# A change to a kernel

A Trainium2 kernel in Tile. Each change is traced through the code before it is run; then its result is given, and at the end why.

## The inputs

From the reference program:

~~~python
D_MODEL = 1024
BATCH = 1
SEQ = 256
DEPTH = 2
CTX_LEN = 256
GRID_W = 64
D_FF = 2816
GLA_HEADS = 4
GLA_DK = 128
GLA_DV = 256
GLA_KEY = GLA_HEADS * GLA_DK
GLA_VAL = GLA_HEADS * GLA_DV
GLA_GATE_RANK = 16
GLA_GATE_TEMP = 16.0
GLA_CHUNK = 64
CONV_WIDTH = 1024
MLA_HEADS = 8
MLA_Q_RANK = 512
MLA_KV_RANK = 256
MLA_NOPE = 128
MLA_ROPE = 64
MLA_V = 128
ATTN_BLOCK = 128
ROPE_THETA = 10000.0
N_BRANCH = 3
N_MOD = 9
LN_EPS = 1e-6
DEEPNORM_ALPHA = (2.0 * DEPTH) ** 0.25
DEEPNORM_BETA = (8.0 * DEPTH) ** -0.25
IN_SIZES = (GLA_KEY, GLA_KEY, GLA_VAL, GLA_VAL, GLA_GATE_RANK, GLA_GATE_RANK,
            CONV_WIDTH, CONV_WIDTH, CONV_WIDTH,
            MLA_Q_RANK, MLA_KV_RANK, MLA_ROPE,
            N_BRANCH * D_MODEL)
IN_WIDTH = GLA_KEY * 2 + GLA_VAL * 2 + GLA_GATE_RANK * 2 + CONV_WIDTH * 3 + MLA_Q_RANK + MLA_KV_RANK + MLA_ROPE + N_BRANCH * D_MODEL
kernel_name = "hybrid_gla_shortconv_mla_dit_trunk"
_drawn_inputs = setup_inputs
def setup_inputs(seed: int = 0) -> dict:
    key = jax.random.key(seed)
    ks = jax.random.split(key, 32)
    nrm = lambda k, shape, s: jax.random.normal(k, shape, jnp.float32) * s
    d = D_MODEL
    return {
        "x": nrm(ks[0], (BATCH, SEQ, d), 1.0),
        "c": nrm(ks[1], (BATCH, d), 1.0),
        "ctx": nrm(ks[2], (BATCH, CTX_LEN, d), 1.0),
        "c_ctx": nrm(ks[3], (d,), 1.0),
        "ada_w": nrm(ks[4], (DEPTH, d, N_MOD * d), d ** -0.5),
        "ada_b": nrm(ks[5], (DEPTH, N_MOD * d), 0.01),
        "ln_w": 1.0 + nrm(ks[6], (DEPTH, 3, d), 0.01),
        "ln_b": nrm(ks[7], (DEPTH, 3, d), 0.01),
        "ffn_w13": nrm(ks[8], (DEPTH, 2, d, 2 * D_FF), d ** -0.5),
        "ffn_w2": nrm(ks[9], (DEPTH, 2, D_FF, d), D_FF ** -0.5 * DEEPNORM_BETA),
        "w_in": nrm(ks[10], (DEPTH, d, IN_WIDTH), d ** -0.5),
        "b_gate": nrm(ks[11], (DEPTH, N_BRANCH * d), 0.01),
        "gla_decay_w": nrm(ks[12], (DEPTH, 2, GLA_GATE_RANK, GLA_KEY), GLA_GATE_RANK ** -0.5),
        "gla_decay_b": nrm(ks[13], (DEPTH, 2, GLA_KEY), 0.01),
        "gla_norm": 1.0 + nrm(ks[14], (DEPTH, GLA_VAL), 0.01),
        "gla_proj": nrm(ks[15], (DEPTH, GLA_VAL, d), GLA_VAL ** -0.5),
        "conv_w": nrm(ks[16], (DEPTH, 3, CONV_WIDTH), 3 ** -0.5),
        "conv_proj": nrm(ks[17], (DEPTH, CONV_WIDTH, d), CONV_WIDTH ** -0.5),
        "mla_q_norm": 1.0 + nrm(ks[18], (DEPTH, MLA_Q_RANK), 0.01),
        "mla_w_uq": nrm(ks[19], (DEPTH, MLA_Q_RANK, MLA_HEADS * (MLA_NOPE + MLA_ROPE)), MLA_Q_RANK ** -0.5),
        "mla_kv_norm": 1.0 + nrm(ks[20], (DEPTH, MLA_KV_RANK), 0.01),
        "mla_w_ukv": nrm(ks[21], (DEPTH, MLA_KV_RANK, MLA_HEADS * (MLA_NOPE + MLA_V)), MLA_KV_RANK ** -0.5),
        "mla_proj": nrm(ks[22], (DEPTH, MLA_HEADS * MLA_V, d), (MLA_HEADS * MLA_V) ** -0.5),
        "w_out": nrm(ks[23], (DEPTH, d, d), d ** -0.5 * DEEPNORM_BETA),
    }
def setup_inputs(seed=0):
    import zlib
    import numpy as np
    out = dict(_drawn_inputs(seed))
    spreads = {}
    factors = {'ada_b': 4.446,
     'b_gate': 8.0,
     'gla_decay_b': 8.0,
     'gla_norm': 8.0,
     'mla_q_norm': 8.0,
     'mla_w_uq': 2.723,
     'mla_kv_norm': 8.0}
    for name, (base, spread) in spreads.items():
        noise = np.random.default_rng([zlib.crc32(name.encode()), seed]).standard_normal(out[name].shape)
        drawn = base * np.exp(spread * noise) if base else spread * noise
        out[name] = jnp.asarray(drawn.astype(out[name].dtype))
    for name, factor in factors.items():
        out[name] = (out[name] * factor).astype(out[name].dtype)
    return out
~~~

## The kernel

This version passes the check below. Parts that the changes do not touch are left out, as marked.

~~~python
import math
from contextlib import ExitStack
import numpy as np
import concourse.bass as bass
import concourse.tile as tile
from concourse import mybir
F32 = mybir.dt.float32
F32R = mybir.dt.float32r
U32 = mybir.dt.uint32
AF = mybir.ActivationFunctionType
ALU = mybir.AluOpType
AX = mybir.AxisListType
PSUM = bass.MemoryType.PSUM
ET = mybir.EngineType
P = 128
D = 1024
DK = D // P
DFF = 2816
NFB = DFF // P
DEPTH = 2
EPS = 1e-6
ALPHA = (2.0 * DEPTH) ** 0.25
H = 4
HM = 8
C_Q, C_K, C_V, C_R, C_GLR = 0, 512, 1024, 2048, 3072
C_Z6, C_Z7, C_Z8, C_CQ, C_CKV, C_KR, C_ZG = 3104, 4128, 5152, 6176, 6688, 6944, 7008
X = slice(0, 256)
C = slice(256, 512)
# ... lines 29 to 31 left out
    same = (j // 64) == (i // 64)
# ... lines 33 to 65 left out
NCST = 10 * P + 513
class Null:
    def __getattr__(self, k):
        return self
    def __call__(self, *a, **kw):
        return self
    def __getitem__(self, i):
        return self
class Ref:
    def __init__(self, name, idx=()):
        self.name, self.idx = name, idx
    def __getitem__(self, i):
        return Ref(self.name, self.idx + (i,))
    def of(self, aps):
        ap = aps[self.name]
        for i in self.idx:
            ap = ap[i]
        return ap
NRAW, NSPL, NU, NT = 5, 3, 50, 9
AHEAD = 2
class Core:
    def __init__(self, ctx, tc, aps, plan=None):
# ... lines 88 to 97 left out
        pool = lambda name, bufs, **kw: ctx.enter_context(tc.tile_pool(name=name, bufs=bufs, **kw))
# ... lines 99 to 104 left out
    def nm(self, s):
        self.n += 1
        return f"{s}_{self.n}"
    def const(self, shape, name, dt=F32):
        return self.pc.tile(shape, dt, name=name, tag=name)
    def U(self, dt=F32, name="u"):
        return self.pu.tile([P, 512], dt, tag="u", name=self.nm(name))
    def T(self, dt=F32, name="t"):
        return self.pt.tile([P, 512], dt, tag="t", name=self.nm(name))
    def PS(self, name="ps"):
        return self.pp.tile([P, 512], F32, tag="ps", name=self.nm(name))
    def S(self, w, name="s", bufs=6):
        return self.pm.tile([P, w], F32, tag=f"{name}{w}", name=self.nm(name), bufs=bufs)
    def pairs(self, n, name):
        return [(self.U(F32R, name + "h"), self.U(F32R, name + "l")) for _ in range(n)]
    def w(self, pieces, kk, split=True):
        if self.dry:
            self.plan.append((pieces, kk, split))
            return (Null(), Null()) if split else Null()
        i = self.i
        self.i += 1
        self._ahead(i)
        t = self.spl.pop(i) if split else self.raws.pop(i)
        wd = sum(p[1] for p in self.plan[i][0])
        v = lambda a: a[:, :kk * wd].rearrange("p (k c) -> p k c", k=kk)
        return (v(t[0]), v(t[1])) if split else v(t)
    def _load_one(self, j):
        pieces, kk, split = self.plan[j]
        wd = sum(p[1] for p in pieces)
        t = self.pw.tile([P, 1024], F32, tag="raw", name=self.nm("raw"), bufs=NRAW)
        v = t[:, :kk * wd].rearrange("p (k c) -> p k c", k=kk)
        o = 0
        for ref, width in pieces:
            self.nc.sync.dma_start(v[:, :, o:o + width], ref.of(self.aps).rearrange("(k p) c -> p k c", p=P))
            o += width
        self.raws[j] = t
    def _split_one(self, j):
        nc = self.nc
        pieces, kk, split = self.plan[j]
        n = kk * sum(p[1] for p in pieces)
        raw = self.raws.pop(j)
        hi = self.pw.tile([P, 1024], F32R, tag="wh", name=self.nm("wh"))
        lo = self.pw.tile([P, 1024], F32R, tag="wl", name=self.nm("wl"))
        nc.scalar.activation(hi[:, :n], raw[:, :n], AF.Copy)
        nc.vector.tensor_tensor(lo[:, :n], raw[:, :n], hi[:, :n].bitcast(F32), op=ALU.subtract)
        self.spl[j] = (hi, lo)
    def _load(self):
        while self.nd < len(self.plan) and len(self.raws) < NRAW:
            if self.nd not in self.spl:
                self._load_one(self.nd)
            self.nd += 1
    def _ahead(self, i):
        self._load()
        end = i + AHEAD + 1 if self.cap is None else max(self.cap, i + 1)
        while self.ns < min(len(self.plan), end):
            if self.plan[self.ns][2] and self.ns not in self.spl:
                if self.ns not in self.raws:
                    break
                self._split_one(self.ns)
            self.ns += 1
            self._load()
    def early(self, n):
        if self.dry:
            return
        at = [j for j in range(self.i, len(self.plan)) if self.plan[j][2] and j not in self.spl][:n]
        for j in at:
            if j not in self.raws:
                self._load_one(j)
            self._split_one(j)
        self.cap = 0
    def hold(self, n):
        if not self.dry:
            self.cap = None if n is None else self.i + n
            if n is None:
                self._ahead(self.i - 1)
    def mm3(self, items, late):
        mm = self.nc.tensor.matmul
        for out, lhs, rhs, start, _ in items:
            mm(out, lhs[0], rhs[0], start=start, stop=False)
            mm(out, lhs[late], rhs[1 - late], start=False, stop=False)
        for out, lhs, rhs, _, stop in items:
            mm(out, lhs[1 - late], rhs[late], start=False, stop=stop)
    def split(self, hi, lo, src, scale=None):
        nc = self.nc
        if scale is None:
            nc.scalar.activation(hi, src, AF.Copy)
            nc.vector.tensor_tensor(lo, src, hi.bitcast(F32), op=ALU.subtract)
        else:
            nc.scalar.activation(hi, src, AF.Copy, scale=scale)
            nc.vector.scalar_tensor_tensor(lo, src, scale, hi.bitcast(F32), op0=ALU.mult, op1=ALU.subtract)
    def fm(self, tiles, act, parts, group=1):
        i = 0
        whole = [slice(parts[0].start, parts[-1].stop)]
        while i < len(tiles):
            n = group if i == 0 else 1
            if n > 1:
                self.hold(n)
            ws = [(self.w(t[0], len(t[1])), t) for t in tiles[i:i + n]]
            for part in (parts if n > 1 else whole):
                for (wh, wl), (_, ks, outs, nk, tp) in ws:
                    if n > 1 and part not in tp:
                        continue
                    self.mm3([(o[:m, part], (wh[:, kk, c0:c0 + m], wl[:, kk, c0:c0 + m]),
                               (act[k][0][:, part], act[k][1][:, part]),
                               k == 0 and part.start == tp[0].start, k == nk - 1 and part.stop == tp[-1].stop)
                              for c0, m, o in outs for kk, k in enumerate(ks)], int(n > 1 and part is not parts[0]))
                    yield
                if n > 1 and part is parts[0]:
                    self.hold(None)
            i += n
    def fm_tiles(self, w, c0, nk, outs, parts, width=256):
        kk = 1024 // width
        return [([(w[k0 * P:(k0 + kk) * P, c0:c0 + width], width)], list(range(k0, k0 + kk)), outs, nk, parts)
                for k0 in range(0, nk, kk)]
    def pair_outs(self, ps):
        return [(b * P, P, p) for b, p in enumerate(ps)]
    def tm_tiles(self, w, nk, half):
        return [(w[k0 * P:(k0 + 2) * P, half * 512:(half + 1) * 512], [k0, k0 + 1]) for k0 in range(0, nk, 2)]
    def tm_mm(self, ps, op, ws, ks, tiles, nk):
        wh, wl = ws
        cols = [slice(t * P, (t + 1) * P) for t in tiles]
        self.mm3([(ps[t], (op[k][0][:, c], op[k][1][:, c]), (wh[:, kk, :], wl[:, kk, :]), k == 0, k == nk - 1)
                  for t, c in zip(tiles, cols) for kk, k in enumerate(ks)], 1)
def run_all(gen, pend=None, first=1, side=None):
    for n, _ in enumerate(gen):
        if pend and n >= first:
            pend.pop(0)()
        if side:
            side()
    while pend:
        pend.pop(0)()
def build(ctx, tc, aps, out, plan=None):
# ... lines 237 to 239 left out
    R = {n: Ref(n) for n in ("ada_w", "ffn_w13", "ffn_w2", "w_in", "gla_proj", "conv_proj", "mla_w_uq",
                             "mla_w_ukv", "mla_proj", "w_out")}
    A_ = aps
# ... lines 243 to 260 left out
    def transpose(o, i):
        pe.transpose(o, i, ident)
# ... lines 263 to 285 left out
    def small_vectors():
        for d in range(2):
            act.activation(sufr[:, d, :], suf[d], AF.Copy)
        pst = g.PS()
        for i in range(2):
            transpose(pst[:, i * P:(i + 1) * P], stage[i][:, :P])
        dve.tensor_copy(sv, pst[:, :256])
        stage.clear()
        dve.tensor_scalar(hbg, vec("b_gate", 0, 48), scalar1=0.5, scalar2=None, op0=ALU.mult)
        dve.tensor_scalar(hgn, vec("gla_norm", 0, 16), scalar1=0.5, scalar2=None, op0=ALU.mult)
# ... lines 296 to 321 left out
    def ada_bias(l, starts):
        bias = g.T(name="adab")
        pool.memset(bias[:, :256], 0.0)
        for q, c0 in enumerate(starts):
            sp.dma_start(bias[32 * q:32 * q + 2, :256], A_["ada_b"][l, c0:c0 + 256].partition_broadcast(2))
        return bias
    def ada_group(l, starts):
# ... lines 329 to 331 left out
        for k in range(8):
            runs = []
            for c0 in starts:
                if runs and sum(runs[-1]) == c0:
                    runs[-1][1] += nq
                else:
# ... lines 338 to 357 left out
            if streams == 2 or k % 2:
                yield
        yield
        ps = g.PS("ada")
        for s_ in range(streams):
            for q in range(4):
                pe.matmul(ps[32 * q:32 * q + 32, :256], pick[:, 1 - s_:33 - s_], acc[s_][q // 2][:, (q % 2) * 256:(q % 2 + 1) * 256],
                          start=s_ == 0, stop=s_ == streams - 1)
        del acc
        yield
        yield from ada_end(l, starts, ps, bias, streams)
    feeds = []
    def feed_parts(l, parts, streams=2):
        for part in parts:
            feeds.append([ada_part(l, part, streams), 8 * streams // 2 + 4])
    def feed(n):
        while n > 0 and feeds:
            try:
                next(feeds[0][0])
                feeds[0][1] -= 1
                n -= 1
            except StopIteration:
                feeds.pop(0)
    owed = [0.0]
    def feed_share(steps):
        owed[0] += sum(n for _, n in feeds) / max(steps, 1)
        n = int(owed[0])
        owed[0] -= n
        feed(n)
    def mod_ab(l, i, ln):
        t = g.pm.tile([P, 2, 8, 2], F32, tag="ab", name=g.nm("ab"), bufs=2)
        A, B = t[:, 0], t[:, 1]
        sh, sc = modT[l][:, 24 * i:24 * i + 8, :], modT[l][:, 24 * i + 8:24 * i + 16, :]
        dve.tensor_scalar(A, sc, scalar1=1.0, scalar2=None, op0=ALU.add)
        if ln is None:
            dve.tensor_copy(B, sh)
        else:
            o = (ln[0] * 3 + ln[1]) * 8
            w = vec("ln_w", o, 8).unsqueeze(2).to_broadcast([P, 8, 2])
            b = vec("ln_b", o, 8).unsqueeze(2).to_broadcast([P, 8, 2])
            dve.tensor_tensor(B, A, b, op=ALU.mult)
            dve.tensor_tensor(B, B, sh, op=ALU.add)
            dve.tensor_tensor(A, A, w, op=ALU.mult)
        return A, B
    ab0 = g.pm.tile([P, 2, 8, 2], F32, tag="ab", name=g.nm("ab"), bufs=2)
    def mod_ab0(half):
        k = slice(4 * half, 4 * half + 4)
        dve.tensor_scalar(ab0[:, 0, k], modT[0][:, 8 + 4 * half:12 + 4 * half, :], scalar1=1.0, scalar2=None, op0=ALU.add)
        dve.tensor_copy(ab0[:, 1, k], modT[0][:, k, :])
    hTh, hTl = g.const([P, 8, 512], "hTh", F32R), g.const([P, 8, 512], "hTl", F32R)
    hT = [(hTh[:, k, :], hTl[:, k, :]) for k in range(8)]
    def to_psum(z):
        bank = g.PS("zT")
        for kk in range(4):
            transpose(bank[:, kk * P:(kk + 1) * P], z[:, kk * P:(kk + 1) * P])
        return bank
    def to_hT(items, ab):
        A, B = ab
        ys = []
        for n, (bank, half, t) in enumerate(items):
            y = g.T(name="y")
            for kk in range(4):
                k, s = half * 4 + kk, t // 2
                o = slice(kk * P, (kk + 1) * P)
                sc, sh = A[:, k, s:s + 1], B[:, k, s:s + 1]
                if n % 2:
                    dve.tensor_scalar(y[:, o], bank[:, o], scalar1=sc, scalar2=sh, op0=ALU.mult, op1=ALU.add)
                else:
                    act.activation(y[:, o], bank[:, o], AF.Identity, scale=sc, bias=sh)
            ys.append(y.rearrange("p (k n) -> p k n", k=4))
        for n, (y4, (_, half, t)) in enumerate(zip(ys, items)):
            at = (slice(None), slice(half * 4, half * 4 + 4), slice(t * P, (t + 1) * P))
            h4, l4 = hTh[at], hTl[at]
            if n % 2:
                act.activation(h4, y4, AF.Copy)
            else:
                dve.tensor_copy(h4, y4)
            dve.tensor_tensor(l4, y4, h4.bitcast(F32), op=ALU.subtract)
    parts_of = lambda tiles: [X, C] if len(tiles) == 4 else [X]
    hs = lambda half: slice(half * 512, (half + 1) * 512)
    def ln_inputs(tiles, l, i, res):
        gate, wb, rs_ = {}, {}, {}
        col = (3 * i + 2) * D
        def load_gate(half):
            for s in sorted({t // 2 for t in tiles}):
                if (s, half) not in gate:
                    gate[s, half] = g.U(name="gate")
                    sp.dma_start(gate[s, half], modD[l][s, col + half * 512:col + (half + 1) * 512].partition_broadcast(P))
        def load_wb():
            for half in range(2):
                for nm in ("ln_w", "ln_b"):
                    if (nm, half) not in wb:
                        wb[nm, half] = g.U(name=nm)
                        sp.dma_start(wb[nm, half], A_[nm][l, i, hs(half)].partition_broadcast(P))
        def load_res(t, half):
            if (t, half) not in rs_:
                rs_[t, half] = g.T(name="res")
                sp.dma_start(rs_[t, half], res(t, half))
        return gate, wb, rs_, load_gate, load_wb, load_res
    def project_ln(op, nk, wsrc, tiles, l, i, gscale, inputs, keep, ab, kept=4):
        gate, wb, rs_, load_gate, load_wb, load_res = inputs
        r, st, mvs = {}, {}, {}
        def evac(t, half, ps):
            u = r[t, half] = g.U(name="r")
            dve.scalar_tensor_tensor(u, ps, gscale, gate[t // 2, half], op0=ALU.mult, op1=ALU.mult)
            dve.scalar_tensor_tensor(u, rs_[t, half], ALPHA, u, op0=ALU.mult, op1=ALU.add)
            if half == 0:
                st[t] = g.pm.tile([P, 2, 6], F32, tag="bn", name=g.nm("bn"), bufs=5)
            dve.bn_stats(st[t][:, half, :], u)
        def stats(t):
            mv, rs = g.S(2, "mv"), g.S(1, "rs")
            dve.bn_aggr(mv, st[t])
            dve.tensor_scalar(rs, mv[:, 1:2], scalar1=EPS, scalar2=None, op0=ALU.add)
            pool.tensor_tensor(rs, rs, mhalf[:, 0:1], op=ALU.pow)
            mvs[t] = mv, rs
        def norm(t, halves=(0, 1)):
            mv, rs = mvs[t]
            for half in halves:
                u = r[t, half]
                dve.tensor_scalar(u, u, scalar1=mv[:, 0:1], scalar2=rs, op0=ALU.subtract, op1=ALU.mult)
        def renew(t, half):
            u = r[t, half]
            dve.tensor_tensor(u, u, wb["ln_w", half], op=ALU.mult)
            dve.tensor_tensor(u, u, wb["ln_b", half], op=ALU.add)
            sp.dma_start(keep(t, half), u)
        def final(t):
            mv, rs = mvs[t]
            for half in range(2):
                u = r[t, half]
                dve.scalar_tensor_tensor(u, u, mv[:, 0:1], wb["ln_w", half], op0=ALU.subtract, op1=ALU.mult)
            for half in range(2):
                u = r[t, half]
                dve.scalar_tensor_tensor(u, u, rs, wb["ln_b", half], op0=ALU.mult, op1=ALU.add)
                sp.dma_start(keep(t, half), u)
        n = len(tiles)
        ps = {t: g.PS("tm") for t in tiles}
        tl = g.tm_tiles(wsrc, nk, 0)
        for j, (src, ks) in enumerate(tl):
            w = g.w([(src, 512)], 2)
            e = j - (len(tl) - 4)
            if n == 4 and e < 0:
                feed_share(-e)
            if e == 0:
                feed(10 ** 6)
                load_gate(0)
            if 0 <= e < n:
                load_res(tiles[e], 0)
            g.tm_mm(ps, op, w, ks, tiles, nk)
        ps2 = {t: g.PS("tm") for t in tiles}
        tl = g.tm_tiles(wsrc, nk, 1)
        again = min(len(tl), 5) if n == 4 else len(tl)
        first = list(tiles)
        jobs = []
        for t in tiles:
            load_res(t, 1)
        seen = [0]
        def step(ts):
            if seen[0] == (2 if nk > 8 else 0):
                load_gate(1)
                load_wb()
            seen[0] += 1
            if first and first[0] in ts:
                t = first.pop(0)
                evac(t, 0, ps[t])
        def job():
            if jobs:
                jobs.pop(0)()
        def run(tls, ts, last=2):
            for src, ks in tls[:-last]:
                w = g.w([(src, 512)], 2)
                for t in ts:
                    g.tm_mm(ps2, op, w, ks, [t], nk)
                    job()
                step(ts)
            g.hold(3)
            ws = [(g.w([(src, 512)], 2), ks) for src, ks in tls[-last:]]
            while first and first[0] in ts:
                step(ts)
            for t in ts:
                for w, ks in ws:
                    g.tm_mm(ps2, op, w, ks, [t], nk)
                job()
                evac(t, 1, ps2[t])
                stats(t)
                if ab is None:
                    final(t)
        pz = {}
        def put(t, halves=(0, 1)):
            for half in halves:
                pz[t, half] = to_psum(r[t, half])
        def onward(ts, halves=(0, 1)):
            for half in halves:
                for t in ts:
                    to_hT([(pz[t, half], half, t)], ab)
        late = [lambda t=t, half=half: renew(t, half) for t in tiles[:kept] for half in range(2)]
        for src, ks in tl[:len(tl) - again]:
            g.tm_mm(ps2, op, g.w([(src, 512)], 2), ks, tiles, nk)
            step(tiles)
        a_, b_ = tiles[:2]
        tl = tl[len(tl) - again:]
        if n == 2:
            if ab is not None:
                jobs += [lambda: None] * (2 * len(tl) - 5) + [lambda: (norm(a_), put(a_))]
            run(tl, tiles, 3)
            if ab is None:
                g.hold(None)
                return [], []
            g.early(1)
            onward([a_])
            norm(b_)
            put(b_)
            to_hT([(pz[b_, half], half, b_) for half in range(2)], ab)
            g.hold(None)
            return [], late
        c_, d_ = tiles[2:]
        run(tl, [a_, b_])
        g.hold(None)
        norm(a_)
        jobs += [lambda: norm(b_), lambda: None, lambda: put(a_), lambda: (onward([a_]), put(b_)), lambda: onward([b_])]
        run(tl, [c_, d_])
        g.hold(None)
        while jobs:
            jobs.pop(0)()
        norm(c_)
        norm(d_)
        return [lambda: (put(c_), put(d_), onward([c_, d_]))], late
    def ffn_in(l, j, hT, tiles, gT, pend, late, opening=None):
        parts = parts_of(tiles)
        full = slice(0, parts[-1].stop)
        w13 = R["ffn_w13"][l, j]
        tiles_of = lambda c0, ps: g.fm_tiles(w13, c0, 8, g.pair_outs(ps), parts)
        psa, psg = {}, {}
        for p in range(NFB // 2):
            if p == 0 and opening is not None:
                psa[0], psg[0], psa[1] = [[g.PS("a") for _ in range(2)] for _ in range(3)]
                opening(tiles_of(0, psa[0]), tiles_of(DFF, psg[0]), tiles_of(256, psa[1]))
            else:
                tl = []
                if p not in psa:
                    psa[p] = [g.PS("a") for _ in range(2)]
                    tl += tiles_of(p * 256, psa[p])
                psg[p] = [g.PS("g") for _ in range(2)]
                tl += tiles_of(DFF + p * 256, psg[p])
                for n, _ in enumerate(g.fm(tl, hT, parts, group=3 if p == 0 and len(parts) > 1 else 1)):
                    if pend and n >= 1:
                        pend.pop(0)()
                    if late and p >= 1:
                        late.pop(0)()
                    elif p >= 2:
                        feed_share(4 * (NFB // 2 - 1 - p) + 2 - n)
            for b in range(2):
                s = g.T(name="sil")
                act.activation(s[:, full], psa[p][b][:, full], AF.Silu)
                dve.tensor_tensor(s[:, full], s[:, full], psg[p][b][:, full], op=ALU.mult)
                h, lo = g.pairs(1, "g")[0]
                g.split(h[:, full], lo[:, full], s[:, full])
                gT.append((h, lo))
        feed(10 ** 6)
    def rms_pow(dst, ss, scale, bias, w=1):
        pool.tensor_scalar(dst, ss, scalar1=scale, scalar2=bias, op0=ALU.mult, op1=ALU.add)
        pool.tensor_tensor(dst, dst, mhalf[:, :w], op=ALU.pow)
    def mla(l, hT, tiles, W, krT, psq, o_all, filler, late):
        parts = parts_of(tiles)
        full = slice(0, parts[-1].stop)
        ntq, np_ = len(tiles), len(parts)
        def renew(now):
            if late and now:
                late.pop(0)()
        cq, sqs = g.pairs(4, "cq"), []
        psk = {t: g.PS("ckv") for t in range(4)}
        pso = {t: psk[t][:, :256] for t in range(4)}
        for src, ks, _, nk, _ in g.fm_tiles(W, C_CKV, 8, None, None):
            g.tm_mm(pso, hT, g.w(src, 4), ks, range(4), 8)
            renew(True)
        psd, psr = g.PS("krd"), g.PS("krr")
        pe.matmul(psd, dup[:64, :], krT[:64, :], start=True, stop=True)
        pe.matmul(psr[:, :256], rotdup[:64, :], krT[:64, :256], start=True, stop=True)
        ckn = []
        for t in range(4):
            sq, ss, n = g.T(name="sq"), g.S(1, "ss"), g.T(name="ckvn")
            act.activation(sq[:, :256], pso[t], AF.Square, accum_out=ss)
            rms_pow(ss, ss, 1.0 / 256, EPS)
            dve.tensor_scalar(n[:, :256], pso[t], scalar1=ss, scalar2=None, op0=ALU.mult)
            ckn.append(n)
# ... lines 642 to 650 left out
        def latent_t():
            pskT = [g.PS("ckvT") for _ in range(2)]
            for t in range(4):
                for b in range(2):
                    transpose(pskT[b][:, t * P:(t + 1) * P], ckn[t][:, b * P:(b + 1) * P])
            for b in range(2):
                g.split(ck[b][0], ck[b][1], pskT[b], vec("mla_kv_norm", 2 * l + b))
        def cq_out(p):
            for b in range(2):
                f = 2 * p + b
                sq = g.T(name="sqq")
                act.activation(sq[:, full], psq[p][b][:, full], AF.Square)
                g.split(cq[f][0][:, full], cq[f][1][:, full], psq[p][b][:, full], vec("mla_q_norm", 4 * l + f))
                sqs.append(sq)
        def qss(p):
            for b in range(2):
                f = 2 * p + b
                for t in tiles:
                    pe.matmul(pss[:, t:t + 1], sqs[f][:, t * P:(t + 1) * P], ones, start=f == 0 and t == 0,
                              stop=f == 3 and t == ntq - 1)
        cq_out(0)
        psq.append([g.PS("cq") for _ in range(2)])
# ... lines 673 to 679 left out
        def q_scale():
            qss(1)
            q_scale_()
        def q_scale_():
          dve.tensor_scalar(rq[:, :ntq], pss[:, :ntq], scalar1=192.0 / 512, scalar2=192.0 * EPS, op0=ALU.mult, op1=ALU.add)
          pool.tensor_tensor(rq[:, :ntq], rq[:, :ntq], mhalf[:, :ntq], op=ALU.pow)
          dve.tensor_scalar(nrq[:, :ntq], rq[:, :ntq], scalar1=-1.0, scalar2=None, op0=ALU.mult)
# ... lines 687 to 765 left out
            def normalise():
                for sm, p_ in zip(sms, pn):
                    dve.reciprocal(sm, sm)
                    dve.tensor_scalar(p_[:, k0:], p_[:, k0:], scalar1=sm, scalar2=None, op0=ALU.mult)
            return pn, normalise
        def prob_t(pn, part):
            res = {}
            for kb2 in range(0 if part is X else 1, 2):
                pst = g.PS("pT")
                for kk in range(2):
                    for n, p_ in enumerate(pn):
                        c0 = kk * 256 + n * P
                        transpose(pst[:, c0:c0 + P], p_[:, kb2 * 256 + kk * P:kb2 * 256 + (kk + 1) * P])
                hl = res[kb2] = g.T(F32R, "pTh"), g.T(F32R, "pTl")
                g.split(hl[0], hl[1], pst)
            return res
        def values(d, j, part, pT, o):
# ... lines 783 to 785 left out
            for kb2 in kbs:
                for kk in range(2):
# ... lines 788 to 790 left out
                    items.append((pso_[:, :256], (v[0][:, vc], v[1][:, vc]), (pT[kb2][0][:, pc], pT[kb2][1][:, pc]),
                                  kb2 == kbs[0] and kk == 0, kb2 == kbs[-1] and kk == 1))
            g.mm3(items, 1)
            g.split(o[0][:, part], o[1][:, part], pso_[:, :256])
# ... lines 795 to 800 left out
        live = {}
        nxt = None
        nu = len(units)
        for i in range(nu + 2):
            if 1 <= i <= nu:
# ... lines 806 to 828 left out
    def gates(l, bi, hT, tiles, W, zg):
        parts = parts_of(tiles)
        full = slice(0, parts[-1].stop)
        for b in range(8):
            ps = g.PS("zg")
            yield from g.fm(g.fm_tiles(W, C_ZG + bi * D + b * P, 8, [(0, P, ps)], parts, 128), hT, parts)
            th = g.U(name="th")
            f = 24 * l + 8 * bi + b
            act.activation(th[:, full], ps[:, full], AF.Tanh, scale=0.5, bias=hbg[:, f:f + 1])
            zg.append(th)
    def branch(l, op, proj, tiles, prev, outp, gts, zg, under=None, side=None):
        parts = parts_of(tiles)
        full = slice(0, parts[-1].stop)
        dst = None if outp is not None else tc.dram_tile([8, P, 512], F32, name=g.nm("mrg"))
        for p in range(4):
            while len(zg) < 2 * p + 2 and next(gts, gts) is None:
                pass
            if prev is not None:
                pv = []
                for b in range(2):
                    u = g.U(name="prev")
                    sp.dma_start(u[:, full], prev[2 * p + b, :, full])
                    pv.append(u)
            psp = [g.PS("pj") for _ in range(2)]
            run_all(g.fm(g.fm_tiles(proj, p * 256, 8, g.pair_outs(psp), parts), op, parts), under and [under.pop(0)], 0, side)
            ms = [g.U(name="mg") for _ in range(2)]
            for b, m in enumerate(ms):
                dve.scalar_tensor_tensor(m[:, full], zg[2 * p + b][:, full], 1.0, psp[b][:, full], op0=ALU.add, op1=ALU.mult)
                if prev is not None:
                    dve.tensor_tensor(m[:, full], m[:, full], pv[b][:, full], op=ALU.add)
            for b, m in enumerate(ms):
                if outp is not None:
                    h, lo = g.pairs(1, "m")[0]
                    g.split(h[:, full], lo[:, full], m[:, full], 0.5)
                    outp.append((h, lo))
                else:
                    pool.dma_start(dst[2 * p + b, :, full], m[:, full])
        return dst
    def conv(l, hT, tiles, W, side):
        parts = parts_of(tiles)
        full = slice(0, parts[-1].stop)
        ns = len(parts)
        r3 = lambda a_: a_[:, full].rearrange("p (s n) -> p s n", s=ns)
        ops = []
        for p in range(4):
            z = []
            ps = [g.PS("z7") for _ in range(2)]
            run_all(g.fm(g.fm_tiles(W, C_Z7 + p * 256, 8, g.pair_outs(ps), parts), hT, parts), side=side)
            for b in range(2):
                t_ = g.T(name="z7")
                act.activation(t_[:, full], ps[b][:, full], AF.Copy)
                z.append(t_)
            ps = [g.PS("z8") for _ in range(2)]
            run_all(g.fm(g.fm_tiles(W, C_Z8 + p * 256, 8, g.pair_outs(ps), parts), hT, parts), side=side)
            for b in range(2):
                y = z[b]
                u_ = g.U(name="cu")
                dve.tensor_tensor(u_[:, full], y[:, full], ps[b][:, full], op=ALU.mult)
                wv = lambda j: vec("conv_w", (l * 3 + j) * 8 + 2 * p + b)
                act.activation(y[:, full], u_[:, full], AF.Copy, scale=wv(1))
                u3, y3 = r3(u_), r3(y)
                dve.scalar_tensor_tensor(y3[:, :, 1:], u3[:, :, :255], wv(0), y3[:, :, 1:], op0=ALU.mult, op1=ALU.add)
                dve.scalar_tensor_tensor(y3[:, :, :255], u3[:, :, 1:], wv(2), y3[:, :, :255], op0=ALU.mult, op1=ALU.add)
            ps = [g.PS("z6") for _ in range(2)]
            run_all(g.fm(g.fm_tiles(W, C_Z6 + p * 256, 8, g.pair_outs(ps), parts), hT, parts), side=side)
            for b in range(2):
                y = z[b]
                dve.tensor_tensor(y[:, full], y[:, full], ps[b][:, full], op=ALU.mult)
                h, lo = g.pairs(1, "cv")[0]
                g.split(h[:, full], lo[:, full], y[:, full])
                ops.append((h, lo))
        return ops
    def decay_weights(l):
        wdec = []
        for d in range(2):
            raw, hi, u = g.T(name="wdr"), g.T(F32R, "wdh"), g.U(F32R, "wd")
            pool.memset(raw, 0.0)
            for r in range(16 * d, 96, 32):
                sp.dma_start(raw[r:r + 16, :], A_["gla_decay_w"][l, d])
            sp.dma_start(raw[96:98, :], A_["gla_decay_b"][l, d].partition_broadcast(2))
            act.activation(hi, raw, AF.Copy)
            dve.scalar_tensor_tensor(u, hi.bitcast(F32), low, raw, op0=ALU.mult, op1=ALU.add)
            wdec.append(u)
        return wdec
    def decays(glS, wdec, gd):
        es = {}
        def grow(ts):
            for t in ts:
                for d in range(2):
                    ps = g.PS("dz")
                    pe.matmul(ps, glS[:98, t * P:(t + 1) * P], wdec[d][:98, :], start=True, stop=True)
                    e = es[t, d] = g.T(name="de")
                    gd[t, d] = g.U(name="gd")
                    act.activation(e, ps, AF.Abs)
                    dve.tensor_scalar(gd[t, d], ps, scalar1=0.0, scalar2=None, op0=ALU.min)
                    act.activation(e, e, AF.Exp, scale=-1.0)
        def log(ts):
            for t in ts:
                for d in range(2):
                    e = es.pop((t, d))
                    act.activation(e, e, AF.Ln, bias=1.0)
                    dve.tensor_tensor(gd[t, d], gd[t, d], e, op=ALU.subtract)
        return [lambda ts=ts, f=f: f(ts) for ts in ((2, 3), (0, 1)) for f in (grow, log)]
    def gla(l, hT, tiles, W, gd, yT):
# ... lines 933 to 935 left out
        after = lambda d, t: order[d][order[d].index(t) + 1] if t != order[d][3] else None
# ... lines 937 to 939 left out
        def split_gd(t):
            for d in range(2):
                if after(d, t) is not None:
                    gdr[t, d] = g.T(F32R, "gdh"), g.T(F32R, "gdl")
                    g.split(*gdr[t, d], gd[t, d])
        def suffix(t):
            ds = [d for d in range(2) if after(d, t) is not None]
            ps = g.PS("kt")
            for h in range(H):
                transpose(ps[:, h * P:(h + 1) * P], kT[t][:, h * P:(h + 1) * P])
            for d in ds:
                sf = g.PS("sf")
                for n, part in enumerate(gdr.pop((t, d))):
                    pe.matmul(sf, sufr[:, d, :], part, start=n == 0, stop=n == 1)
                u = ksuf[t, d] = g.U(name="ks")
                act.activation(u, sf, AF.Exp)
                dve.tensor_tensor(u, u, ps, op=ALU.mult)
# ... lines 957 to 970 left out
            first, second = (0, 1) if d == 0 else (1, 0)
            c0, c1 = slice(64 * first, 64 * first + 64), slice(64 * second, 64 * second + 64)
            qe, ke, x_ = g.U(name="qe"), g.U(name="ke"), g.U(name="qx")
            qe3, ke3 = h3(qe), h3(ke)
            qx, kx = h3(x_[:, :256]), h3(x_[:, 256:])
            act.activation(qe, bc, AF.Exp)
            act.activation(ke, bc, AF.Exp, scale=-1.0)
            dve.tensor_tensor(kx, bl3[:, :, first:first + 1].to_broadcast([P, H, 64]), b3[:, :, c0], op=ALU.subtract)
            act.activation(kx, kx, AF.Exp)
            dve.tensor_tensor(qe, qe, qT[t], op=ALU.mult)
            dve.tensor_tensor(ke, ke, kT[t], op=ALU.mult)
            dve.tensor_tensor(qx, qe3[:, :, c1], eb3[:, :, first:first + 1].to_broadcast([P, H, 64]), op=ALU.mult)
            dve.tensor_tensor(kx, kx, h3(kT[t])[:, :, c0], op=ALU.mult)
            work[t, d] = (qe3, ke3, qx, kx, c0, c1)
        def scores(t):
            u = att[t] = g.U(name="at")
            p4s = [g.PS("A").rearrange("p (d h n) -> p d h n", d=2, h=2) for _ in range(2)]
            heads_ = [(hp, d, hh) for hp in range(2) for d in range(2) for hh in range(2)]
            for hp, d, hh in heads_:
                qe3, ke3 = work[t, d][:2]
                pe.matmul(p4s[hp][:, d, hh, :], ke3[:, 2 * hp + hh, :], qe3[:, 2 * hp + hh, :], start=True, stop=True)
            for hp in range(2):
                for hh in range(2):
                    for d in range(2):
                        qe3, ke3, qx, kx, c0, c1 = work[t, d]
                        h = 2 * hp + hh
                        pe.matmul(p4s[hp][c0, d, hh, c1], kx[:, h, :], qe3[:, h, c1], start=True, stop=True)
            for hp, p4 in enumerate(p4s):
                tm = g.T(name="Tm")
                pool.memset(tm, 0.0)
                for d in range(2):
                    dve.copy_predicated(tm[:, d * 256:(d + 1) * 256].rearrange("p (h n) -> p h n", h=2),
                                        msk[d].unsqueeze(1).to_broadcast([P, 2, P]), p4[:, d])
                dve.tensor_tensor(u[:, hp * 256:(hp + 1) * 256], tm[:, :256], tm[:, 256:], op=ALU.add)
        def state(t, d):
            new = []
            for hp in range(2):
                pi = g.PS("inc")
                for hh in range(2):
                    h = 2 * hp + hh
                    pe.matmul(pi[:, hh * 256:(hh + 1) * 256], ksuf[t, d][:, h * P:(h + 1) * P], vh(t, h), start=True, stop=True)
                u = g.U(name="S")
                prev = S.get((d, t))
                if prev is None:
                    act.activation(u, pi, AF.Copy)
                else:
                    for hh in range(2):
                        h = 2 * hp + hh
                        cc = slice(hh * 256, (hh + 1) * 256)
                        dve.scalar_tensor_tensor(u[:, cc], prev[hp][:, cc], tots[t, d][:, h:h + 1], pi[:, cc], op0=ALU.mult, op1=ALU.add)
                new.append(u)
            S[d, after(d, t)] = new
        def output(t):
            ss = g.S(4, "oss")
            pos = [g.PS("go") for _ in range(2)]
            st = [d for d in range(2) if (d, t) in S]
            at = lambda h: (pos[h // 2], slice((h % 2) * 256, (h % 2 + 1) * 256))
            for h in range(H):
                po, cc = at(h)
                pe.matmul(po[:, cc], att[t][:, h * P:(h + 1) * P], vh(t, h), start=h % 2 == 0, stop=not st and h % 2 == 1)
            for h in range(H):
                po, cc = at(h)
                for d in st:
                    qe3, ke3, qx, kx, c0, c1 = work[t, d]
                    s_ = S[d, t][h // 2][:, cc]
                    last_ = h % 2 == 1 and d == st[-1]
                    pe.matmul(po[c0, cc], qe3[:, h, c0], s_, start=False, stop=last_)
                    pe.matmul(po[c1, cc], qx[:, h, :], s_, start=False, stop=last_)
            for h in range(H):
                po, cc = at(h)
                j = g.T(name="j")
                act.activation(j[:, cc], po[:, cc], AF.Square, accum_out=ss[:, h:h + 1])
            rms_pow(ss, ss, 1.0 / 256, EPS, 4)
            for h in range(H):
                cc = slice((h % 2) * 256, (h % 2 + 1) * 256)
                u = sr[t, h // 2]
                dve.scalar_tensor_tensor(u[:, cc], pos[h // 2][:, cc], ss[:, h:h + 1], u[:, cc], op0=ALU.mult, op1=ALU.mult)
        def to_yT(s):
            if not yT:
                yT.extend(g.pairs(8, "yT"))
            part = (X, C)[s]
            for k2 in range(4):
                ps = g.PS("yT")
                for kk in range(2):
                    k = 2 * k2 + kk
                    for tt in range(2):
                        c0 = kk * 256 + tt * P
                        transpose(ps[:, c0:c0 + P], sr[2 * s + tt, k // 4][:, (k % 4) * P:(k % 4 + 1) * P])
                for kk in range(2):
                    k = 2 * k2 + kk
                    g.split(yT[k][0][:, part], yT[k][1][:, part], ps[:, kk * 256:(kk + 1) * 256], hgn[:, 8 * l + k:8 * l + k + 1])
        def qk(c0, dst, toks, pp, scale):
            for t in toks:
                dst[t] = g.U(name="qkT")
            for p in range(2):
                ps = [g.PS("qk") for _ in range(2)]
                yield from g.fm(g.fm_tiles(W, c0 + p * 256, 8, g.pair_outs(ps), pp), hT, pp)
                for b in range(2):
                    h = 2 * p + b
                    for t in toks:
                        act.activation(dst[t][:, h * P:(h + 1) * P], ps[b][:, t * P:(t + 1) * P], AF.Copy, scale=scale)
        def tok(c0, toks, put):
            for half in range(2):
                ps = {t: g.PS("tok") for t in toks}
                for src, ks in g.tm_tiles(W[:, c0:c0 + D], 8, half):
                    g.tm_mm(ps, hT, g.w([(src, 512)], 2), ks, toks, 8)
                    yield
                for t in toks:
                    put(t, half, ps[t])
        def put_v(t, half, ps):
            v[t, half] = g.U(name="v")
            act.activation(v[t, half], ps, AF.Copy)
        def put_r(t, half, ps):
            u = sr[t, half] = g.U(name="sr")
            act.activation(u, ps, AF.Tanh, scale=0.5)
            dve.scalar_tensor_tensor(u, u, 1.0, ps, op0=ALU.add, op1=ALU.mult)
        todo = []
        for n, t in enumerate((2, 3, 0, 1)):
            todo.append((3 + n, lambda t=t: split_gd(t)))
            todo.append((4 + n, lambda t=t: suffix(t)))
        n = 8
        for t in (2, 3, 0, 1):
            for d in range(2):
                if t in tiles or after(d, t) is not None:
                    todo.append((n, lambda t=t, d=d: within(t, d)))
                    n += 1
            if t in tiles:
                todo.append((n, lambda t=t: scores(t)))
        for n, (t, d) in enumerate(((2, 0), (3, 1), (3, 0), (2, 1), (0, 0), (1, 1))):
            todo.append((16 + n, lambda t=t, d=d: state(t, d)))
        def gemms():
            yield from qk(C_K, kT, every, [X, C], 1.0)
            yield from qk(C_Q, qT, tiles, parts, P ** -0.5)
            yield from tok(C_V, every, put_v)
            yield from tok(C_R, tiles, put_r)
        for n, _ in enumerate(gemms()):
            took = 0
            while todo and todo[0][0] <= n and took < 2:
                todo.pop(0)[1]()
                took += 1
        rest = [f for _, f in todo]
        for t in [t for t in (2, 3) if t in tiles] + [0, 1]:
            rest.append(lambda t=t: output(t))
        def both():
            if len(tiles) == 4:
                to_yT(1)
            to_yT(0)
        rest.append(both)
        return rest
    def mixer(l, hT, tiles, m, pend, late, inputs):
        W = R["w_in"][l]
        parts = parts_of(tiles)
        ps, psq = g.PS("krglr"), [[g.PS("cq") for _ in range(2)]]
        tl = [([(W[:, C_KR:C_KR + 64], 64), (W[:, C_GLR:C_GLR + 32], 32)], list(range(8)), [(0, 96, ps)], 8, [X, C])]
        run_all(g.fm(g.fm_tiles(W, C_CQ, 8, g.pair_outs(psq[0]), parts) + tl, hT, [X, C], 3), pend)
        krT, glS = g.U(name="krT"), g.U(F32R, "glS")
        act.activation(krT[:64, :], ps[:64, :], AF.Copy)
        act.activation(glS[64:96, :], ps[64:96, :], AF.Copy)
        act.activation(glS[0:32, :], ps[64:96, :], AF.Copy)
        dve.tensor_tensor(glS[32:64, :], ps[64:96, :], glS[64:96, :].bitcast(F32), op=ALU.subtract)
        dve.tensor_copy(glS[96:128, :], ones[96:128, :].to_broadcast([32, 512]))
        zg = [[], [], []]
        gts = [gates(l, b, hT, tiles, W, zg[b]) for b in range(3)]
        o, yT = [], []
        mla(l, hT, tiles, W, krT, psq, o, gts[2], late)
        gd = {}
        mg = branch(l, o, R["mla_proj"][l], tiles, None, None, gts[2], zg[2], decays(glS, decay_weights(l), gd))
        o.clear()
        for f in gla(l, hT, tiles, W, gd, yT):
            f()
            next(gts[0], None)
        side = lambda: feed(1)
        mg = branch(l, yT, R["gla_proj"][l], tiles, mg, None, gts[0], zg[0], side=side)
        cv = conv(l, hT, tiles, W, side)
        load_gate, load_wb, load_res = inputs[3:]
        branch(l, cv, R["conv_proj"][l], tiles, mg, m, gts[1], zg[1],
               [lambda: [load_gate(half) for half in range(2)], load_wb, lambda: [load_res(t, 0) for t in tiles]], side)
        feed(10 ** 6)
    src = {}
    for t in range(4):
        a = A_["x"][0] if t < 2 else A_["ctx"][0]
        for half in range(2):
            src[t, half] = a[(t % 2) * P:(t % 2 + 1) * P, hs(half)]
    res = lambda t, half: src[t, half]
    raw = {t: [g.U(name="x") for _ in range(2)] for t in range(4)}
    def load_x(t, half):
        sp.dma_start(raw[t][half], src[t, half])
    half_table = lambda half: ada_group(0, [512 * half, 512 * half + 256, D + 512 * half, D + 512 * half + 256])
    for n, _ in enumerate(half_table(0)):
        if n == 2:
            g.early(1)
        if n in (3, 4, 5):
            half, t0 = ((0, 0), (0, 2), (1, 0))[n - 3]
            for t in (t0, t0 + 1):
                load_x(t, half)
    def bring(ts, half):
        to_hT([(to_psum(raw[t][half]), half, t) for t in ts], (ab0[:, 0], ab0[:, 1]))
    def opening(ta, tg, tb):
        mm = lambda t, w, part, bs=(0, 1): g.mm3([(
            t[2][b][2][:, part], (w[0][:, kk, b * P:(b + 1) * P], w[1][:, kk, b * P:(b + 1) * P]),
            (hT[k][0][:, part], hT[k][1][:, part]), k == 0 and part.start == 0, k == 7 and part.stop == 512)
            for b in bs for kk, k in enumerate(t[1])], 0)
        full = slice(0, 512)
        second = half_table(1)
        mod_ab0(0)
        bring((0, 1), 0)
        g.hold(2)
        wa, wg = g.w(ta[0][0], 4), g.w(tg[0][0], 4)
        for n, (t, w, part) in enumerate(((ta, wa, X), (tg, wg, X), (ta, wa, C), (tg, wg, C))):
            mm(t[0], w, part)
            if n == 0:
                bring((2, 3), 0)
            if n == 1:
                g.early(1)
            next(second)
            next(second)
        del wa, wg, w
        next(second)
        g.early(1)
        wb = g.w(tb[0][0], 4)
        mm(tb[0], wb, full, (0,))
        run_all(second)
        mod_ab0(1)
        bring((0, 1), 1)
        mm(tb[0], wb, full, (1,))
        g.hold(2)
        for t in (2, 3):
            load_x(t, 1)
        wa, wg = g.w(ta[1][0], 4), g.w(tg[1][0], 4)
        mm(ta[1], wa, X)
        bring((2, 3), 1)
        g.hold(None)
        mm(tg[1], wg, X)
        mm(ta[1], wa, C)
        mm(tg[1], wg, C)
        wb = g.w(tb[1][0], 4)
        mm(tb[1], wb, full)
        feed_parts(0, (2, 3, 4))
    pend, late = [load_small] + [lambda: None] * 3 + [small_vectors], []
    def kept(name):
        d = tc.dram_tile([512, D], F32, name=name)
        return lambda t, half: d[t * P:(t + 1) * P, hs(half)]
    for l in range(DEPTH):
        last = l == DEPTH - 1
        tiles = [0, 1, 2, 3]
        if last:
            feed_parts(l, (4,))
            feed_parts(l, (5, 6), 1)
        gT = []
        ffn_in(l, 0, hT, tiles, gT, pend, late, opening if l == 0 else None)
        k1 = kept(f"h{l}a")
        ab = mod_ab(l, 1, (l, 0))
        feed_parts(l, (7, 8) if last else (5,), 1 if last else 2)
        pend, late = project_ln(gT, NFB, R["ffn_w2"][l, 0], tiles, l, 0, 0.5, ln_inputs(tiles, l, 0, res), k1, ab,
                                2 if last else 4)
        if last:
            tiles = [0, 1]
        m = []
        inputs = ln_inputs(tiles, l, 1, k1)
        if not last:
            feed_parts(l, (6, 7, 8))
        mixer(l, hT, tiles, m, pend, late, inputs)
        k2 = kept(f"h{l}b")
        pend, late = project_ln(m, 8, R["w_out"][l], tiles, l, 1, 1.0, inputs, k2, mod_ab(l, 2, (l, 1)))
        if not last:
            feed_parts(l + 1, (0, 1, 2))
        gT = []
        ffn_in(l, 1, hT, tiles, gT, pend, late)
        if last:
            o2 = out[0]
            project_ln(gT, NFB, R["ffn_w2"][l, 1], tiles, l, 2, 0.5, ln_inputs(tiles, l, 2, k2),
                       lambda t, half: o2[t * P:(t + 1) * P, hs(half)], None)
        else:
            k3 = kept(f"h{l}c")
            ab = mod_ab(l + 1, 0, (l, 2))
            feed_parts(l + 1, (3,))
            pend, late = project_ln(gT, NFB, R["ffn_w2"][l, 1], tiles, l, 2, 0.5, ln_inputs(tiles, l, 2, k2), k3, ab)
            res = k3
    return g.plan
_INS = ["x", "c", "ctx", "c_ctx", "ada_w", "ada_b", "ln_w", "ln_b", "ffn_w13", "ffn_w2", "w_in", "b_gate",
        "gla_decay_w", "gla_decay_b", "gla_norm", "gla_proj", "conv_w", "conv_proj", "mla_q_norm", "mla_w_uq",
        "mla_kv_norm", "mla_w_ukv", "mla_proj", "w_out"]
def emit(tc, aps, out):
    plan = build(None, Null(), {n: Null() for n in aps}, Null())
    with ExitStack() as ctx, tc.manual_schedule():
        build(ctx, tc, aps, out, plan)
def kernel(**inputs):
    import concourse.bacc as bacc
    from concourse.bass_utils import run_bass_kernel_spmd
    nc = bacc.Bacc("TRN2", target_bir_lowering=False, num_devices=1)
    arrays, aps = {}, {}
    data = {n: np.ascontiguousarray(inputs[n]) for n in _INS}
    data["cst"] = shape_constants()
    for n, a in data.items():
        arrays[f"in_{n}_dram"] = a
        aps[n] = nc.dram_tensor(f"in_{n}_dram", a.shape, mybir.dt.from_np(a.dtype), kind="ExternalInput").ap()
    out = nc.dram_tensor("out_0_dram", (1, 256, D), F32, kind="ExternalOutput").ap()
    with tile.TileContext(nc) as tc:
        emit(tc, aps, out)
    r = run_bass_kernel_spmd(nc, [arrays], core_ids=[0])
    return r.results[0]["out_0_dram"]
~~~

## The check

Each version is built for the chip and then run in the instruction-level simulator with its race detector on. The run must end, and the outputs must be finite and agree with the reference within bounds. A version can fail by a data race, a semaphore race, a deadlock, NaN or inf, wrong values, a read of memory that it has not written, or a refusal by the build. The simulator fills memory that was never written with NaN and refuses most reads of bytes that still belong to an earlier tile. Tile gives a tile its slot at its first write; tiles of one tag take their slots in the order in which the code first writes them, while other ready work may be reordered; a deadlock over slots is found when the kernel is built.

## Change 1, to the kernel above

~~~diff
--- before.py
+++ after.py
@@ -495,10 +495,9 @@
         for j, (src, ks) in enumerate(tl):
             w = g.w([(src, 512)], 2)
             e = j - (len(tl) - 4)
-            if n == 4 and e < 0:
-                feed_share(-e)
+            if n == 4:
+                feed_share(4 - e)
             if e == 0:
-                feed(10 ** 6)
                 load_gate(0)
             if 0 <= e < n:
                 load_res(tiles[e], 0)
@@ -1108,6 +1107,10 @@
             while todo and todo[0][0] <= n and took < 2:
                 todo.pop(0)[1]()
                 took += 1
+            if len(tiles) == 2 and 8 <= n < 16:
+                if n == 8:
+                    feed_parts(l, (8,), 1)
+                feed_share(16 - n)
         rest = [f for _, f in todo]
         for t in [t for t in (2, 3) if t in tiles] + [0, 1]:
             rest.append(lambda t=t: output(t))
@@ -1139,7 +1142,10 @@
         for f in gla(l, hT, tiles, W, gd, yT):
             f()
             next(gts[0], None)
-        side = lambda: feed(1)
+        sides = [40]
+        def side():
+            feed_share(sides[0])
+            sides[0] -= 1
         mg = branch(l, yT, R["gla_proj"][l], tiles, mg, None, gts[0], zg[0], side=side)
         cv = conv(l, hT, tiles, W, side)
         load_gate, load_wb, load_res = inputs[3:]
@@ -1220,7 +1226,8 @@
         ffn_in(l, 0, hT, tiles, gT, pend, late, opening if l == 0 else None)
         k1 = kept(f"h{l}a")
         ab = mod_ab(l, 1, (l, 0))
-        feed_parts(l, (7, 8) if last else (5,), 1 if last else 2)
+        if last:
+            feed_parts(l, (7,), 1)
         pend, late = project_ln(gT, NFB, R["ffn_w2"][l, 0], tiles, l, 0, 0.5, ln_inputs(tiles, l, 0, res), k1, ab,
                                 2 if last else 4)
         if last:
@@ -1228,12 +1235,13 @@
         m = []
         inputs = ln_inputs(tiles, l, 1, k1)
         if not last:
-            feed_parts(l, (6, 7, 8))
+            feed_parts(l, (5, 6, 7, 8))
+            feed_parts(l + 1, (0,))
         mixer(l, hT, tiles, m, pend, late, inputs)
         k2 = kept(f"h{l}b")
         pend, late = project_ln(m, 8, R["w_out"][l], tiles, l, 1, 1.0, inputs, k2, mod_ab(l, 2, (l, 1)))
         if not last:
-            feed_parts(l + 1, (0, 1, 2))
+            feed_parts(l + 1, (1, 2, 3))
         gT = []
         ffn_in(l, 1, hT, tiles, gT, pend, late)
         if last:
@@ -1243,7 +1251,6 @@
         else:
             k3 = kept(f"h{l}c")
             ab = mod_ab(l + 1, 0, (l, 2))
-            feed_parts(l + 1, (3,))
             pend, late = project_ln(gT, NFB, R["ffn_w2"][l, 1], tiles, l, 2, 0.5, ln_inputs(tiles, l, 2, k2), k3, ab)
             res = k3
     return g.plan
~~~

### Trace

**1. The diff, hunk by hunk.**
- `project_ln`, first half: `feed_share(4 - e)` on every trip replaces a share for `e < 0` plus a drain at `e == 0`. This touches the order of ada generators against `load_gate(0)`, `load_res` (tag "t") and the "tm" banks.
- `gla`: with two tiles, part 8 is queued at n = 8 and shared over n = 8..15.
- `mixer`: `side` becomes a share counted down from 40.
- Main loop: `feed_parts` of part 5 (layer 0) and part 8 (layer 1) move later. Part (l+1, 0) moves into the mixer and (l+1, 3) into `ffn_in`.

**2. Which part each consumer needs.** `mod_ab(l, i)` reads `modT[l][:, 24*i:24*i+16]`, parts 3i and 3i+1. `load_gate` reads column `(3*i+2)*D` of `modD`, part 3i+2. Each must be written earlier in the code than its read.

**3. Layer 0, first FFN.** `opening` queues 2, 3, 4, and `ffn_in` ends with `feed(10 ** 6)`. `mod_ab(0, 1)` needs 3 and 4, which are done. In `project_ln`, `feeds` is empty, so `feed_share` adds 0 and `feed(0)` returns. `load_gate(0)` reads part 2, done.

**4. Layer 0 mixer.** Five parts are queued at 12 steps each, 60 in all. How often is `side` called? `fm_tiles` with nk = 8 and width 256 gives 2 tiles, and group 1 yields once per tile. The gla branch gives 4×2 = 8, `conv` 4×3×2 = 24, the conv branch 8, total 40. So `sides[0]` runs 40..1, about 1.5 steps a call.

Is part 5 finished before its `load_gate`? That is the first `under` entry, popped at the conv branch's first yield, before that yield's `side`. By then 32 calls have fed about 48 counted steps, and part 5 is the first 12. It is written, provided its real step count is near 12. The visible yields (8 in the loop, 2 after) fit, though `ada_end` is left out. `feed(10 ** 6)` closes the mixer before `mod_ab(l, 2, ...)` reads 6 and 7, and before part 8's gate.

**5. Layer 0, the rest.** The `w_out` `project_ln` has 4 trips, e = 0..3, and no feeds. Then 1, 2, 3 of layer 1 are queued and drained by `ffn_in`. `mod_ab(1, 0)` reads parts 0 (drained in the mixer) and 1. The last `project_ln` of layer 0 reads part 8 of layer 0, with empty feeds.

**6. Layer 1, first FFN.** Parts 4, 5, 6 are drained in `ffn_in`. `mod_ab(1, 1)` reads 3 and 4, done. Part 7 is then queued with one stream, counted as 8. `tl` has 11 entries, e = -7..3, so the divisors run 11..1. On the last trip the share is the entire remaining count, and the fraction in `owed` cannot reduce it: `int(owed + remaining)` is at least `remaining`. `load_gate(0)` needs part 2, drained in layer 0's second `ffn_in`.

**7. PSUM at the end of that loop.** The four `ps` banks are live, and the first `tm_mm(ps2, ...)` over four tiles writes four more before `step` evacuates any. With the eight banks the Trainium skill gives per partition, those eight leave none to spare for an "ada" bank that remains unread. Can part 7 be suspended with a bank open?

Visible for one stream: 4 yields in the loop (`k % 2`), one before `ps = g.PS("ada")`, one after the matmuls, then `ada_end`. Eight calls to `next` therefore pass the matmuls at the sixth yield and run two further pieces of `ada_end`. A bank would stay open only if `ada_end` kept a PSUM read behind its second yield. `ada_end` is left out; no printed line shows such a read, and the count `8 * streams // 2 + 4` agrees with matmul, then two closing pieces. This stays a risk, not a finding.

**8. Slots of "u" and "t" there.** `gT` holds 22 pairs, 44 of the 50 "u" slots; `load_gate(0)` makes 46. Even two accumulators from tag "u" (their tag is not shown) make 48. The next new "u" tile is `r` in `evac`, after the first `ps2` pass has read operands k = 0, 1 for the last time, freeing four. Tag "t": four `res` tiles during the feed, eight after `load_res(t, 1)`, plus `adab`, is 9, equal to NT.

**9. "t" and "u" in layer 0's conv branch.** Feeding now reaches sides 37..40, after `load_res(t, 0)` takes four "t" slots; `adab` makes five, and four remain. For "u" at p = 3: 16 conv operands, 12 `m`, 8 gates and weights, 2 `zg`, 2 `prev` is 40; four accumulators would make 44. The `mg` tiles follow the operands' last read in `fm`. No printed count exceeds 50; what `ada_part` stages is left out.

**10. Part 8 in `gla`, layer 1.** K yields n = 0..3, Q n = 4..7, V n = 8..15. The todo list runs split and suffix for the four tiles at n = 3..7, at most two a step, so the three-bank `suffix` is over before n = 8. In n = 8..15 four "tok" banks are live, `scores` takes two, and one "ada" bank makes seven. `within` is partly left out. `feed_share(16 - n)` divides by 8..1. If part 7 has an unfinished tail, `feed` runs it first, takes its `StopIteration`, and goes on to part 8. `state` comes at n ≥ 16.

**11. After that.** A tail of part 8 would get 0 from `feed_share`, but `feed(10 ** 6)` ends the mixer, before `mod_ab(1, 2, ...)` and the final `load_gate`. Two-tile `fm` also yields once per tile, so 40 holds again.

**12. Names and the dry run.** `feed_parts` and `feed_share` are in `build`'s scope and `l` is a parameter of `gla`. `sides` is a list, so `side` may change it without a declaration. The dry build takes the same feeding decisions, so the order of `g.w` calls matches the plan. Each new write of `modT` or `modD` precedes its readers in the code, so Tile orders them; no access is added outside Tile's tracking.

**13. Weighing.** Every moved part is issued before its first reader, so stale or unwritten modulation is ruled out. The riskiest new access is part 7's "ada" bank running up to the `ps2` matmuls. It is closed by `feed_share(4 - e)` dividing by 1 at e = 3, given that the count of 8 covers the PSUM reads. A slot deadlock is the remaining alternative. The forecast is a pass.

Verdict before the run: it passes the check (chance of passing: 75 in 100).

### Result

The version passed the check. It also gave the right result on a Trainium2 chip.

## Why change 1 passed

A near version deadlocked:

~~~text
DeadlockException: Deadlock detected!
Tile raw_2866_16183 (needed by I-16184, InstDMACopy from kernel.py::138) is waiting for a slot of tag 'raw' of pool 'w' (bufs=5); all of that tag's slots are held by raw_2778_15837, raw_2807_15937, raw_2810_15961, raw_2819_15999, raw_2846_16104.
Tile p_2858_16171 (needed by I-16172, InstActivation from kernel.py::762) is waiting for a slot of tag 't' of pool 't' (bufs=9); all of that tag's slots are held by acc_2540_14418, acc_2541_14419, adab_2539_14412, pTh_2848_16135, pTh_2851_16144, pTl_2849_16136, pTl_2852_16145, p_2834_16060, p_2836_16063.
[cut]
~~~

From that version to this one:

~~~diff
--- before.py
+++ after.py
@@ -496,6 +496,6 @@
             w = g.w([(src, 512)], 2)
             e = j - (len(tl) - 4)
-            if n == 4 and e < 0:
-                feed_share(len(tl) - 5 - e)
+            if n == 4:
+                feed_share(4 - e)
             if e == 0:
                 load_gate(0)
@@ -1108,4 +1108,8 @@
                 todo.pop(0)[1]()
                 took += 1
+            if len(tiles) == 2 and 8 <= n < 16:
+                if n == 8:
+                    feed_parts(l, (8,), 1)
+                feed_share(16 - n)
         rest = [f for _, f in todo]
         for t in [t for t in (2, 3) if t in tiles] + [0, 1]:
@@ -1139,5 +1143,8 @@
             f()
             next(gts[0], None)
-        side = lambda: feed(1)
+        sides = [40]
+        def side():
+            feed_share(sides[0])
+            sides[0] -= 1
         mg = branch(l, yT, R["gla_proj"][l], tiles, mg, None, gts[0], zg[0], side=side)
         cv = conv(l, hT, tiles, W, side)
@@ -1214,5 +1221,6 @@
         tiles = [0, 1, 2, 3]
         if last:
-            feed_parts(l, (5, 6, 7), 1)
+            feed_parts(l, (4,))
+            feed_parts(l, (5, 6), 1)
         gT = []
         ffn_in(l, 0, hT, tiles, gT, pend, late, opening if l == 0 else None)
@@ -1220,5 +1228,5 @@
         ab = mod_ab(l, 1, (l, 0))
         if last:
-            feed_parts(l, (8,), 1)
+            feed_parts(l, (7,), 1)
         pend, late = project_ln(gT, NFB, R["ffn_w2"][l, 0], tiles, l, 0, 0.5, ln_inputs(tiles, l, 0, res), k1, ab,
                                 2 if last else 4)
@@ -1229,9 +1237,10 @@
         if not last:
             feed_parts(l, (5, 6, 7, 8))
+            feed_parts(l + 1, (0,))
         mixer(l, hT, tiles, m, pend, late, inputs)
         k2 = kept(f"h{l}b")
         pend, late = project_ln(m, 8, R["w_out"][l], tiles, l, 1, 1.0, inputs, k2, mod_ab(l, 2, (l, 1)))
         if not last:
-            feed_parts(l + 1, (2, 3, 4))
+            feed_parts(l + 1, (1, 2, 3))
         gT = []
         ffn_in(l, 1, hT, tiles, gT, pend, late)
~~~

The version could most easily have broken in layer 1's `mla`, where tag "t" has only `NT` = 9 slots and no `feed` call stands in its printed lines. An ada part suspended there would keep its slots throughout.

The near version did this. It queued part 8 before `project_ln` and fed only under `if n == 4 and e < 0`, with `feed_share(len(tl) - 5 - e)`. That is seven trips with divisors 13..7, which run about four of the eight counted steps if `owed` starts near 0. Both accumulators are still live then, since the matmuls that read them come only later. The message names `acc_2540_14418`, `acc_2541_14419` and `adab_2539_14412` among the nine holders of "t", with `p_2858_16171` waiting. That these belong to part 8 is likely; the message does not name the part.

Here `feed_share(4 - e)` runs on all eleven trips with divisors 11..1, so the last trip feeds all that remains of part 7's count of eight, past the matmuls that read `acc`. Part 8 is queued only at `if n == 8:` in `gla`, after `mla`, and its last share divides by 1 at n = 15. The kernel before the change was protected by `feed(10 ** 6)` at `e == 0`. The rule that "t" has nine slots comes from the code and the message.

The trace in hindsight. Step 6 decided it: divisors "11..1" spend the whole count. Its danger was misplaced: steps 7 and 13 guard the "ada" PSUM bank, while the near run shows tag "t" through `mla`, which no step counts.

Step 8 is false in "four `res` tiles during the feed": the last feed precedes `load_res` at e = 3, so three. Its "makes 48" guesses tag "u"; the message puts accumulators in "t", so 46 "u", and at most 3 + 3 = 6 "t".

Step 9, "four remain", is false: a two-stream part's four accumulators and `adab`, with four `res`, make 9, so none remain while all are live. Its "44" should be 40.

Steps 4, 7 and 10 rested on the left-out `ada_end` or `within`; the pass settles those doubts for this version.

To carry over. When background generators are rescheduled, count which tiles a suspended one keeps in each tag across the next stretch that never feeds it, and check that the last share before that stretch divides by 1.
